# A change to a kernel

A Trainium2 kernel in raw Bass. Each change is traced through the code before it is run; then its result is given, and at the end why.

## The inputs

From the reference program:

~~~python
D_MODEL = 1024
BATCH = 1
SEQ = 256
DEPTH = 2
CHUNK = 64
N_MIXERS = 2
N_ATTN_LAYERS = (DEPTH + 1) // 2
N_REC_LAYERS = DEPTH // 2
N_HEADS = 16
HEAD_DIM = D_MODEL // N_HEADS
LEFT_CHUNKS = 8
BAND_CHUNKS = LEFT_CHUNKS + 1
BAND = BAND_CHUNKS * CHUNK
MAX_REL_DIST = 128
N_REL = 2 * MAX_REL_DIST + 1
NEG_INF = -1e30
D_RNN = D_MODEL
N_RG_BLOCKS = 8
RG_BLOCK = D_RNN // N_RG_BLOCKS
CONV_WIDTH = 4
RG_C = 8.0
D_FF = 4 * D_MODEL
RMS_EPS = 1e-6
N_A = DEPTH // 2
N_B = DEPTH - N_A
PLE_DIM = 256
RWKV_HEAD = 64
RWKV_HEADS = D_MODEL // RWKV_HEAD
DECAY_LORA = 64
ICLR_LORA = 64
GN_EPS = 64e-5
DIFF_HEAD = 64
DIFF_HEADS = D_MODEL // (2 * DIFF_HEAD)
ROPE_DIMS = DIFF_HEAD // 4
ROPE_THETA = 500000.0
Q_BLOCK = 128
NORM_EPS = 1e-6
SUBLN_EPS = 1e-5
_drawn_inputs = setup_inputs
def setup_inputs(seed=0):
    out = dict(first_inputs(seed))
    for name, value in second_inputs(seed + 1).items():
        if name != "x":
            out[name + "_2"] = value
    return out
def setup_inputs(seed=0):
    import zlib
    import numpy as np
    out = dict(_drawn_inputs(seed))
    spreads = {}
    factors = {'rec_b_ga': 8.0,
     'rec_b_gx': 8.0,
     'norm_post_2': 3.445,
     'a_lnx_g_2': 4.387,
     'a_lnx_b_2': 3.594,
     'kv_norm_2': 4.99,
     'b_subln_2': 6.981,
     'ple_norm_2': 3.707}
    for name, (base, spread) in spreads.items():
        noise = np.random.default_rng([zlib.crc32(name.encode()), seed]).standard_normal(out[name].shape)
        drawn = base * np.exp(spread * noise) if base else spread * noise
        out[name] = jnp.asarray(drawn.astype(out[name].dtype))
    for name, factor in factors.items():
        out[name] = (out[name] * factor).astype(out[name].dtype)
    return out
~~~

## The kernel

This version passes the check below. Parts that the changes do not touch are left out, as marked.

~~~python
from contextlib import ExitStack
import numpy as np
import concourse.bass as bass
from concourse import mybir
ALU = mybir.AluOpType
ACT = mybir.ActivationFunctionType
F32 = mybir.dt.float32
F32R = mybir.dt.float32r
AX = mybir.AxisListType
P = 128
SEQ, D, DFF = 256, 1024, 4096
NT, KT = SEQ // P, D // P
HALF = 512
HEADS, HD = 16, 64
EPS = 1e-6
# ... lines 16 to 18 left out
W_RKVG, W_OUT_A, W_PLE0, W_KV, W_QG, W_OUT_B, W_PLE1, W_TILES = 47, 55, 57, 60, 64, 68, 70, 73
# ... lines 20 to 23 left out
COLS = ["norm_mix0", "norm_mix1", "norm_mlp0", "norm_mlp1", "b_in_x", "b_in_y", "conv_w0", "conv_w1", "conv_w2",
        "conv_w3", "conv_b", "b_ga", "b_gx", "a_param", "norm_pre0", "norm_pre1", "kv_norm",
        "mu0", "mu1", "mu2", "mu3", "mu4", "mu5"]
ROWS = ["b_o", "norm_final", "w0", "a0", "k_k", "k_a", "r_k", "lnx_g", "lnx_b", "norm_post0", "ple_norm0",
# ... lines 28 to 35 left out
def shape_constants():
# ... lines 37 to 54 left out
    put("cos", np.cos(tok.astype(np.float64)))
    put("sin", np.sin(tok.astype(np.float64)))
# ... lines 57 to 63 stand in the diff
        def sem(name):
            return ctx.enter_context(nc.semaphore(name))
# ... lines 66 to 70 left out
        arena = sb("arena", [P, ARENA])
# ... lines 72 to 76 left out
        psum = ctx.enter_context(nc.psum_tensor("psum", [P, 8, HALF], F32))
        def C(name):
            a, n = CONSTS[name]
            return con[:, a:a + n]
        ident = C("ident")
        def c8(name):
            return col[:, COLS.index(name), :]
# ... lines 84 to 89 left out
        def view(off, *dims):
            n = int(np.prod(dims))
            assert off + n <= ARENA, (off, dims)
            return shaped(arena[:, off:off + n], dims)
# ... lines 94 to 109 left out
        S = 2048
# ... lines 111 to 118 left out
        stat_sum, stat_var, stat_root, rstd_ready = sem("stat_sum"), sem("stat_var"), sem("stat_root"), sem("rstd_ready")
        h_ready = sem("h_ready")
        tp_filled = sem("tp_filled")
        tp_act, tp_dve = sem("tp_act"), sem("tp_dve")
# ... lines 123 to 129 stand in the diff
        for _i in range(T_H8 + 1):
# ... lines 131 to 137 left out
        def bank_out(eng, g):
            if ACT_BANKS[g + 1]:
                eng.wait_ge(tp_act, ACT_BANKS[g + 1])
            if DVE_BANKS[g + 1]:
                eng.wait_ge(tp_dve, DVE_BANKS[g + 1])
        def pe_transposes(pe, inst, src):
            for b in range(4):
                g = 4 * inst + b
                if PREVIOUS[g] is not None:
                    bank_out(pe, PREVIOUS[g])
                for j in range(2):
                    for t in range(NT):
                        ins = nc.tensor.transpose(psum[:, BANK_OF[g], (2 * j + t) * P:(2 * j + t + 1) * P],
                                                  src[:, t, (2 * b + j) * P:(2 * b + j + 1) * P], ident)
                ins.then_inc(tp_filled, 1)
        def filling(g):
            return psum[:, BANK_OF[g], :].rearrange("p (j t) -> p j t", j=2)
        def evacuate(eng, inst, b, dst, gain=None):
            g = 4 * inst + b
            eng.wait_ge(tp_filled, g + 1)
            on_act = b % 2 == 0
            assert on_act == (eng is engines["act"])
            if gain is None:
                dd = dst[:, 2 * b:2 * b + 2, :]
                ins = nc.scalar.copy(dd, filling(g)) if on_act else nc.vector.tensor_copy(dd, filling(g))
            else:
                for j in range(2):
                    k = 2 * b + j
                    if on_act:
                        ins = nc.scalar.activation(dst[:, k, :], filling(g)[:, j, :], ACT.Copy, scale=gain[:, k:k + 1])
                    else:
                        ins = nc.vector.tensor_scalar(dst[:, k, :], filling(g)[:, j, :], gain[:, k:k + 1], None, ALU.mult)
            ins.then_inc(tp_act if on_act else tp_dve, 1)
# ... lines 171 to 197 left out
        def evacuated(eng, inst):
            bank_out(eng, 4 * inst + 3)
# ... lines 200 to 208 left out
        xn_ready, pad_zero, decay_ready, decay_part, m2_ready, m_ready, g_ready = (
            sem(n) for n in ("xn_ready", "pad_zero", "decay_ready", "decay_part", "m2_ready", "m_ready", "g_ready"))
        lor_landed, lam_landed = sem("lor_landed"), sem("lam_landed")
        mix_ready, lora_filled, lora_out, lora2_filled, lora2_read, sig_ready, cum_filled, cum_prev, decays, last_filled, last_read = (
            sem(n) for n in ("mix_ready", "lora_filled", "lora_out", "lora2_filled", "lora2_read", "sig_ready",
                             "cum_filled", "cum_prev", "decays", "last_filled", "last_read"))
# ... lines 215 to 221 stand in the diff
            sem(n) for n in ("state_filled", "state_ready", "ys_filled", "y_sq", "y_var", "y_root", "y_ready",
# ... lines 223 to 248 left out
        def used(eng, n):
            used_piece(eng, 4 * n + 3)
# ... lines 251 to 259 left out
        def pe_chunk(pe, n, c, lhs, banks_free, ready=None):
            for i in range(4):
                m = 4 * n + i
                piece_ready(pe, m)
                if ready is not None:
                    ready(i)
                if i == 0 and banks_free is not None:
                    banks_free(pe, c)
                for t in range(NT):
                    tt = slice(t * P, (t + 1) * P)
                    for j in range(2):
                        k = 2 * i + j
                        if n in PLAIN:
                            pairs = ((lhs[:, k, tt], raw(m, 2, HALF)[:, j, :]),)
                        else:
                            pairs = parts([x_[:, k, tt] for x_ in lhs], (high(m, 2, HALF)[:, j, :], low(m, 2, HALF)[:, j, :]))
                        for q, (a, b) in enumerate(pairs):
                            ins = nc.tensor.matmul(psum[:, 2 * (c % 2) + t, :], a, b, start=(k == 0 and q == 0),
                                                   stop=(k == KT - 1 and q == len(pairs) - 1))
                ins.then_inc(piece_used, 1)
# ... lines 280 to 296 left out
        vN, kap, bet, kN = (view(i * S, NT, D) for i in (0, 1, 2, 3))
        Pd, Pi, Pp, aN, rN = (view(i * S, NT, D) for i in (4, 5, 6, 7, 8))
        gN, tmp1, tmp2, sg = view(9 * S, NT, D), view(9 * S, NT, D), view(10 * S, NT, D), view(11 * S, NT, D)
        yN = rN
        KR = view(4 * S, KT, 2, SEQ)
        bT, khT = view(6 * S, KT, SEQ), view(7 * S, KT, SEQ)
# ... lines 303 to 309 stand in the diff
        WORK = 23040
        MN = view(10 * S, KT, 5, 64)
# ... lines 312 to 319 left out
        xg = view(9 * S, KT, SEQ)
        bonus_v = row[:, 0:2, :]
        bon = little(32).rearrange("p (t h) -> p t h", t=NT)
        pc = little(32).rearrange("p (f g) -> p f g", f=KT)
        nrm = [[little(16).rearrange("p (t h) -> p t h", t=NT) for _ in range(2)] for _ in range(2)]
        mu_y, vr_y, rt_y, rs_y = (little(32).rearrange("p (t h) -> p t h", t=NT) for _ in range(4))
# ... lines 326 to 332 stand in the diff
# ... lines 333 to 436 left out
# ... lines 437 to 450 stand in the diff
                if m == 9:
                    sp.dma_start(spread, bass.AP(relt.tensor, 0, [[0, P], [1, HEADS * 384]])).then_inc(spread_stored, 16)
# ... lines 453 to 461 stand in the diff
            def low_until(until):
                for m in range(made[0], until):
                    if m // 4 not in PLAIN:
                        pool.wait_ge(high_made, SPLITS[m] + 1)
                        nc.gpsimd.tensor_tensor(low(m), raw(m), read(high(m)), ALU.subtract).then_inc(low_made, 1)
                made[0] = until
            def load_row(r):
# ... lines 469 to 485 stand in the diff
            pool.wait_ge(decays, 3)
# ... lines 487 to 497 left out
            load_row(9)
            pool.wait_ge(proj_act, 4)
# ... lines 500 to 505 stand in the diff
                    nc.gpsimd.tensor_tensor(U[b][:, :, 0, :], U[b][:, :, 1, :], ident.unsqueeze(1).broadcast_to([P, 4, P]),
                                            ALU.add).then_inc(core_pool[b], 1)
            for q in range(2):
                pool.wait_ge(xg_high, q + 1)
# ... lines 510 to 521 stand in the diff
            n = 5
            for i, (a, count) in enumerate(((kD, 2), (qD, 6))):
# ... lines 524 to 533 left out
                nc.gpsimd.tensor_tensor(x1, rt[0], rt[1], ALU.subtract)
# ... lines 535 to 540 stand in the diff
        @block.scalar
        def _(act):
            engines["act"] = act
            steps = [0]
            def settle(ins):
                steps[0] += 1
                ins.then_inc(act_step, 1)
                act.wait_ge(act_step, steps[0])
            def moments(i, src=h):
                for t in range(NT):
                    ins = nc.scalar.activation(junk_at(i)[:, t, :], src[:, t, :], ACT.Square, accum_out=ss[:, 2 * i + t:2 * i + t + 1])
                ins.then_inc(stat_sum, 1)
# ... lines 553 to 559 stand in the diff
# ... lines 560 to 568 left out
# ... lines 569 to 574 stand in the diff
                act.wait_ge(rstd_ready, 1)
                nc.scalar.activation(dst[:, 0, half * HALF:(half + 1) * HALF], psum[:, 2 * (c % 2), :], ACT.Copy,
                                     scale=rstd[:, 0:1]).then_inc(qkv_act, 1)
# ... lines 578 to 586 stand in the diff
            act.wait_ge(decay_part, 1)
            nc.scalar.activation(spt[1], spt[0], ACT.Exp, scale=-1.0).then_inc(decay_part, 1)
# ... lines 589 to 594 stand in the diff
# ... lines 595 to 626 left out
            for q in range(2):
                act.wait_ge(o_ready, 5 + q)
                u = slice(4 * q, 4 * q + 4)
# ... lines 630 to 678 stand in the diff
# ... lines 679 to 709 left out
            nc.scalar.activation(rt_y, vr_y, ACT.Sqrt).then_inc(y_root, 1)
            for j in range(2):
# ... lines 712 to 717 stand in the diff
                    used(act, first + c)
                    nc.scalar.copy(yo[:, :, c * HALF:(c + 1) * HALF], pair_out(c)).then_inc(yo_act, 1)
                act.wait_ge(yo_act, 2 * e_n + 2)
                moments(i, yo)
            def embed(i, tile, e_n, T):
# ... lines 723 to 728 left out
                for c in range(2):
                    split_for(tile + 1 + c)
                    used(act, tile + 1 + c)
                    nc.scalar.activation(ge[:, :, c * HALF:(c + 1) * HALF], pair_out(c), ACT.Sigmoid).then_inc(gate_act, 1)
                act.wait_ge(ge_ready, 2 * e_n + 2)
# ... lines 734 to 740 stand in the diff
            act.wait_ge(lam_sum, 1)
            nc.scalar.activation(lame, lams, ACT.Exp).then_inc(lam_exp, 1)
# ... lines 743 to 773 left out
            for g in range(2):
                act.wait_ge(pv_done, HEADS + 4 * g + 4)
                dst = oD[:, :, g * HALF:(g + 1) * HALF].rearrange("p t (h d) -> p h t d", d=P)
                src = psum[:, 2 * g:2 * g + 2, :].rearrange("p b (h t d) -> p (b h) t d", h=2, t=NT)
                ins = nc.scalar.copy(dst, src)
            settle(ins)
            nc.scalar.activation(oD2, oD, ACT.Square).then_inc(o_sq, 1)
            act.wait_ge(o_var, 1)
# ... lines 782 to 787 stand in the diff
            engines["dve"] = dve
            steps = [0]
            def settle(ins):
                steps[0] += 1
                ins.then_inc(dve_step, 1)
                dve.wait_ge(dve_step, steps[0])
            def rms(i, n=D, eps=EPS):
                dve.wait_ge(stat_sum, i + 1)
                nc.vector.tensor_scalar(var[:, 2 * i:2 * i + 2], ss[:, 2 * i:2 * i + 2], 1.0 / n, eps, ALU.mult,
                                        ALU.add).then_inc(stat_var, 1)
                dve.wait_ge(stat_root, i + 1)
                nc.vector.reciprocal(rstd[:, 2 * i:2 * i + 2], root[:, 2 * i:2 * i + 2]).then_inc(rstd_ready, 1)
                dve.wait_ge(rstd_ready, i + 1)
            def residual(first, chunks=2):
                for c in range(chunks):
                    used(dve, first + c)
                    for t in range(NT):
                        part = h[:, t, c * HALF:(c + 1) * HALF]
                        ins = nc.vector.tensor_tensor(part, psum[:, 2 * (c % 2) + t, :], part, ALU.add)
                ins.then_inc(h_ready, 1)
# ... lines 808 to 813 stand in the diff
                                        rstd[:, 1:2], None, ALU.mult).then_inc(qkv_dve, 1)
# ... lines 815 to 820 stand in the diff
# ... lines 821 to 829 left out
                if hh >= 6 and hh % 4 == 2:
# ... lines 831 to 836 stand in the diff
# ... lines 837 to 849 left out
            settle(nc.vector.tensor_tensor(spt[3], spt[3], spt[4], ALU.add))
# ... lines 851 to 856 stand in the diff
                ins.then_inc(xn_ready, 1)
            def row_of(name):
                r = ROWS.index(name)
                dve.wait_ge(row_landed[r % 5], 16 * (r // 5 + 1))
                return row[:, r % 5, :]
# ... lines 862 to 903 left out
            for q in range(2):
# ... lines 905 to 913 left out
# ... lines 914 to 959 stand in the diff
# ... lines 960 to 974 left out
                settle(nc.vector.reciprocal(nrm[j][1], nrm[j][1]))
# ... lines 976 to 986 stand in the diff
                nc.vector.tensor_tensor(rN[:, :, hl], pr, Pd[:, :, hl], ALU.mult)
                nc.vector.tensor_tensor(tmp1[:, :, hl], pr, kN[:, :, hl], ALU.mult).then_inc(proj_dve, 1)
# ... lines 989 to 992 left out
            mix(5)
# ... lines 994 to 999 stand in the diff
# ... lines 1000 to 1007 left out
                        elif s_ == 1:
                            src = psum[:, B:B + 2, 0:256].rearrange("p h (t n) -> p h t n", t=2)
# ... lines 1010 to 1062 left out
            dve.wait_ge(bv_ready, 1)
# ... lines 1064 to 1069 stand in the diff
                for t in range(NT):
# ... lines 1071 to 1075 left out
            def embed_dve(i, e_n, T, name):
# ... lines 1077 to 1081 left out
                    nc.vector.tensor_tensor(ge[:, :, hl], ge[:, :, hl], eN[:, :, hl], ALU.mult).then_inc(ge_ready, 1)
# ... lines 1083 to 1091 stand in the diff
            settle(nc.vector.tensor_tensor(lamp, lv[:, :, 0, :], lv[:, :, 1, :], ALU.mult))
# ... lines 1093 to 1141 left out
            dve.wait_ge(kv_act, 8)
# ... lines 1143 to 1148 stand in the diff
        def _(pe):
# ... lines 1150 to 1155 stand in the diff
                    pe.wait_ge(qkv_dve, c - 1)
            pe_linear(pe, W_QKV, 6, xT2, qkv_free, transposed(pe, T_H0))
            pe.wait_ge(qkv_act, 6)
            pe.wait_ge(qkv_dve, 6)
# ... lines 1160 to 1165 stand in the diff
                        pe.wait_ge(sc_read, hh - 1)
# ... lines 1167 to 1186 left out
                    nc.tensor.matmul(o[:, 1], pt[:, 128:256], v[:, 1], start=False, stop=True).then_inc(pv_done, 1)
# ... lines 1188 to 1196 stand in the diff
# ... lines 1197 to 1211 left out
            for i in range(4):
                pe.wait_ge(x_read, i + 1)
                for j in range(2):
# ... lines 1215 to 1276 stand in the diff
# ... lines 1277 to 1383 left out
# ... lines 1384 to 1389 stand in the diff
# ... lines 1390 to 1400 left out
# ... lines 1401 to 1407 stand in the diff
# ... lines 1408 to 1443 left out
# ... lines 1444 to 1449 stand in the diff
# ... lines 1450 to 1464 left out
        half = f("ple_w_2")[i].reshape(2, P, D).transpose(1, 0, 2).reshape(P, 2048)
# ... lines 1466 to 1480 left out
# ... lines 1481 to 1487 stand in the diff
# ... lines 1488 to 1499 left out
    b_in, cw, mu = f("rec_b_in")[0], f("rec_conv_w")[0], f("a_mu_2")[0]
# ... lines 1501 to 1505 left out
    cols = np.stack([col(vals[n]) for n in COLS], 1)
# ... lines 1507 to 1511 left out
    rows = np.stack([rv[n] for n in ROWS])
    rel = f("attn_rel_bias")[0][:, ::-1]
    relt = np.concatenate([rel[:, :1]] * 127 + [rel], 1)
    lora1 = np.stack([f(n)[0].reshape(KT, P, 64).transpose(1, 0, 2) for n in ("a_w1_2", "a_a1_2")], 1)
    lora2 = np.stack([f(n)[0] for n in ("a_w2_2", "a_a2_2")], 1)
    pT = f("p_2")[:, 0].transpose(0, 2, 1).reshape(2, 2, P, SEQ).transpose(2, 0, 1, 3)
    lam = f("b_lambda_2")[0].reshape(1, 256)
# ... lines 1519 to 1531 left out
~~~

## The check

Each version is built for the chip and then run in the instruction-level simulator with its race detector on. The run must end, and the outputs must be finite and agree with the reference within bounds. A version can fail by a data race, a semaphore race, a deadlock, NaN or inf, wrong values, a read of memory that it has not written, or a refusal by the build. The simulator fills memory that was never written with NaN and refuses most reads of bytes that still belong to an earlier tile. The race detector takes semaphore waits and drains, with what follows from them, as order. Queue order serves between TensorE's matmuls and transposes, except in the row-tile case below; on another engine it does not order a compute instruction's write after an earlier compute instruction's read, whatever the distance. It also counts as data races, when nothing orders them, two engines on one PSUM bank and 32-partition quadrant, reads included; two matmuls from different row tiles of one tiling mode into one bank and quadrant; and two Pool instructions in which different Q7 cores both read or both write the same 16 partitions, the cores being counted from each operand's start partition. A wait on an engine's compute instruction covers its earlier compute instructions. Most reads of SBUF or PSUM bytes last written under another tensor's name are refused, padding included.

## Change 1, to the kernel above

~~~diff
--- before.py
+++ after.py
@@ -57,7 +57,7 @@
     put("eye2", (i[:, None] % 64) == np.arange(64)[None, :])
     put("last", np.stack([i == 63, i == 127], 1))
     return c
-def build(nc, x, w, cols, rows, consts, relt, lora1, lora2, pT, lam, out):
+def build(nc, x, w, cols, rows, consts, relt, lora1, lora2, pT, lam, out, upto=99, dump=None):
     with ExitStack() as ctx:
         def sb(name, shape):
             return ctx.enter_context(nc.sbuf_tensor(name, shape, F32))
@@ -123,7 +123,7 @@
         out_stored = sem("out_stored")
         N_STATS = 12
         ss, var, root, rstd = little(2 * N_STATS), little(2 * N_STATS), little(2 * N_STATS), little(2 * N_STATS)
-        (T_H0, T_Q, T_K, T_O, T_H1, T_N2, T_H3, T_N5, T_KAP, T_RH, T_BET, T_KH, T_YA, T_H6, T_H7, T_KB, T_QB, T_OB,
+        (T_H0, T_Q, T_K, T_O, T_H1, T_N2, T_H3, T_N5, T_BET, T_KAP, T_RH, T_KH, T_YA, T_H6, T_H7, T_KB, T_QB, T_OB,
          T_H8) = range(19)
         SPLIT_T = {T_H0, T_O, T_H1, T_N2, T_H3, T_YA, T_H6, T_H7, T_OB, T_H8}
         BANK_OF, ACT_BANKS, DVE_BANKS, PREVIOUS, _last = [], [0], [0], [], {}
@@ -215,7 +215,7 @@
         proj_act, proj_dve, kk_raw, kk_sq, kk_var, kk_root, kk_unit, k_ready, beta_kap, khat, bonus = (
             sem(n) for n in ("proj_act", "proj_dve", "kk_raw", "kk_sq", "kk_var", "kk_root", "kk_unit", "k_ready",
                              "beta_kap", "khat", "bonus"))
-        xg_high, xg_low = sem("xg_high"), sem("xg_low")
+        xg_high, xg_low, hg_ready = sem("xg_high"), sem("xg_low"), sem("hg_ready")
         core_filled, core_dve, core_act, core_pool = ([sem(f"{n}{b}") for b in range(2)] for n in
                                                       ("core_filled", "core_dve", "core_act", "core_pool"))
         state_filled, state_ready, ys_filled, y_sq, y_var, y_root, y_ready, bv_ready, y_cent = (
@@ -303,7 +303,7 @@
         xTs = view(XT, KT, SEQ + 1)
         dT = view(14 * S, KT, SEQ)
         xm = [view(13 * S, KT, SEQ), view(12 * S, KT, SEQ)]
-        xn5 = view(13 * S, NT, D)
+        xn5 = view(4 * S, NT, D)
         lora2_sb = view(8 * S, 2, D)
         lora1_sb = view(9 * S, 2, KT, 64)
         lt = view(10 * S, 2, SEQ)
@@ -326,7 +326,10 @@
         yo, eN, ge = view(3 * S, NT, D), view(4 * S, NT, D), view(5 * S, NT, D)
         posted = view(6 * S, NT, D)
         pT_sb = view(7 * S, 2, SEQ)
-        MIX = [4, 5, 1, 0, 2, 3]
+        MIXES = ["k", "w", "a", "v", "r", "g"]
+        MU = {"r": 0, "k": 1, "v": 2, "g": 3, "w": 4, "a": 5}
+        mixture = {"k": xm[0], "w": view(4 * S, KT, SEQ), "a": view(5 * S, KT, SEQ), "v": xm[1], "r": xm[0], "g": xg}
+        hg = view(2 * S, NT, D)
         DVE_AT = {s_: i for i, s_ in enumerate(["x0", "x1", "x2", "x3", 1, 2, 3, 4, 5, 6, 7, 8, 9, 11])}
         ACT_AT = {s_: i for i, s_ in enumerate([2, 3, 4, 6, 8, 10, 11])}
         PE_AT = {s_: i for i, s_ in enumerate(["x0", "x1", "x2", "x3"] + list(range(1, 12)))}
@@ -437,14 +440,14 @@
         def ODD_EVEN(inst):
             return [0, 2], [1, 3]
         AHEAD = 6
-        TF = [(T_KAP, KR[:, :, 0, :]), (T_RH, KR[:, :, 1, :]), (T_BET, bT), (T_KH, khT)]
+        TF = [(T_BET, bT), (T_KAP, KR[:, :, 0, :]), (T_RH, KR[:, :, 1, :]), (T_KH, khT)]
         block = ctx.enter_context(nc.Block())
         @block.sync
         def _(sp):
             sp.dma_start(h[:, :, :], x.rearrange("(t p) d -> p t d", p=P)).then_inc(x_landed, 16)
             sp.dma_start(con[:, :], consts).then_inc(par_landed, 16)
             sp.dma_start(col[:, :, :], cols).then_inc(par_landed, 16)
-            for m in range(4 * W_TILES):
+            for m in range(4 * (W_TILES if upto > 90 else {1: 0, 2: 6, 3: 8, 4: 24, 5: 31, 6: 47, 7: 47, 8: 55, 9: 55, 10: 57, 11: 60, 12: 70}[upto])):
                 if m >= RING:
                     used_piece(sp, m - RING)
                 sp.dma_start(ring[:, m % RING, :], w[m]).then_inc(piece_landed[m % RING], 16)
@@ -453,9 +456,20 @@
                 if m == 17:
                     sp.wait_ge(spread_stored, 16)
                     sp.dma_start(bias[:, :, 0:256], bass.AP(spread.tensor, 127, [[HEADS * 384 - 1, P], [384, HEADS], [1, 256]])).then_inc(bias_ready, 16)
-            sp.wait_ge(h_ready, 9)
-            sp.dma_start(out.rearrange("(t p) d -> p t d", p=P), h[:, :, :]).then_inc(out_stored, 16)
-            sp.wait_ge(out_stored, 16)
+            if upto < 90:
+                sp.wait_ge(h_ready, {1: 0, 2: 0, 3: 1, 4: 2, 5: 3, 6: 4, 7: 5, 8: 5, 9: 5, 10: 6, 11: 7, 12: 8}[upto])
+                if upto == 8:
+                    sp.wait_ge(proj_act, 6)
+                if upto == 9:
+                    sp.wait_ge(y_ready, 1)
+                evacuated(sp, {1: T_H0, 2: T_K, 3: T_O, 4: T_H1, 5: T_N2, 6: T_H3, 7: T_H3, 8: T_KH, 9: T_KH, 10: T_YA, 11: T_H6, 12: T_OB}[upto])
+                src = h[:, :, :] if dump is None else dump(view)
+                sp.dma_start(out.rearrange("(t p) d -> p t d", p=P), src).then_inc(out_stored, 16)
+                sp.wait_ge(out_stored, 16)
+            else:
+                sp.wait_ge(h_ready, 9)
+                sp.dma_start(out.rearrange("(t p) d -> p t d", p=P), h[:, :, :]).then_inc(out_stored, 16)
+                sp.wait_ge(out_stored, 16)
         @block.gpsimd
         def _(pool):
             made = [0]
@@ -469,17 +483,22 @@
                 pool.dma_start(row[:, r % 5, :], bass.AP(rows.tensor, r * D, [[0, P], [1, D]])).then_inc(row_landed[r % 5], 16)
             for r in range(5):
                 load_row(r)
+            if upto == 1:
+                return
             low_until(20)
             pool.wait_ge(bias_ready, 16)
             nc.gpsimd.memset(bias[0:64, :, 192:256], -1e30).then_inc(pool_step, 1)
             pool.wait_ge(pool_step, 1)
             nc.gpsimd.tensor_copy(bias[:, :, 256:384], bias[:, :, 128:256]).then_inc(mask_set, 1)
-            low_until(4 * W_RKVG)
-            pool.wait_ge(h_ready, 5)
-            load_row(5)
-            load_row(6)
+            low_until(4 * (W_RKVG if upto > 5 else {2: 6, 3: 8, 4: 24, 5: 31}[upto]))
+            if upto < 8:
+                return
+            pool.wait_ge(h_ready, 3)
             pool.dma_start(lora1_sb, lora1).then_inc(lor_landed, 16)
             pool.dma_start(lora2_sb[0:64], lora2).then_inc(lor_landed, 16)
+            load_row(5)
+            pool.wait_ge(hg_ready, 1)
+            load_row(6)
             pool.wait_ge(lora2_read, 2)
             load_row(7)
             load_row(8)
@@ -500,6 +519,8 @@
             pool.wait_ge(bonus, 2)
             nc.gpsimd.tensor_tensor(bonus_v.rearrange("p t (h d) -> p t h d", d=HD), vN.rearrange("p t (h d) -> p t h d", d=HD),
                                     bon.unsqueeze(3).broadcast_to([P, NT, HEADS, HD]), ALU.mult).then_inc(bv_ready, 1)
+            if upto == 8:
+                return
             for pp in range(4):
                 for b in range(2):
                     core_wait(pool, core_dve, DVE_AT, pp, b, "x3")
@@ -510,12 +531,19 @@
                 u = slice(4 * q, 4 * q + 4)
                 nc.gpsimd.tensor_tensor(XBL[:, u, :], xg[:, u, :], read(XBH[:, u, :]), ALU.subtract).then_inc(xg_low, 1)
                 low_until(4 * W_RKVG + 26 + 6 * q)
+            if upto == 9:
+                return
             low_until(4 * W_PLE0)
             used(pool, W_RKVG + 7)
             pool.dma_start(pT_sb, pT[:, 0]).then_inc(lor_landed, 16)
             pool.wait_ge(y_ready, 1)
             for r in range(10, 14):
                 load_row(r)
+            if upto == 10:
+                return
+            if upto == 11:
+                low_until(4 * W_KV)
+                return
             pool.dma_start(lamb, bass.AP(lam.tensor, 0, [[0, P], [64, 4], [1, 64]])).then_inc(lam_landed, 16)
             cosb = C("cos").rearrange("p (t f) -> p t f", t=NT).unsqueeze(2).broadcast_to([P, NT, 16, 8])
             sinb = C("sin").rearrange("p (t f) -> p t f", t=NT).unsqueeze(2).broadcast_to([P, NT, 16, 8])
@@ -535,6 +563,8 @@
                 nc.gpsimd.tensor_tensor(x2, rt[2], rt[3], ALU.add).then_inc(roped, 1)
                 pool.wait_ge(roped, i + 1)
             low_until(4 * W_PLE1)
+            if upto == 12:
+                return
             pool.wait_ge(od_ready, 1)
             pool.dma_start(pT_sb, pT[:, 1]).then_inc(lor_landed, 16)
             low_until(4 * W_TILES)
@@ -553,7 +583,7 @@
                 act.wait_ge(stat_var, i + 1)
                 nc.scalar.activation(root[:, 2 * i:2 * i + 2], var[:, 2 * i:2 * i + 2], ACT.Sqrt).then_inc(stat_root, 1)
             made = [0]
-            LAST = 4 * W_TILES
+            LAST = 4 * (W_TILES if upto > 90 else {1: 0, 2: 6, 3: 8, 4: 24, 5: 31, 6: 47, 7: 47, 8: 55, 9: 55, 10: 57, 11: 60, 12: 70}[upto])
             def split_until(until):
                 for m in range(made[0], min(until, LAST)):
                     if m // 4 not in PLAIN:
@@ -569,6 +599,8 @@
             evacuate_high(act, T_H0, (XH, c8("norm_mix0")))
             split_until(4)
             moments(0)
+            if upto == 1:
+                return
             for c, (dst, half) in enumerate(QKV):
                 split_for(W_QKV + c)
                 used(act, W_QKV + c)
@@ -578,9 +610,13 @@
             for inst, dst in ((T_Q, qT), (T_K, kT)):
                 for b in (0, 2):
                     evacuate(act, inst, b, dst)
+            if upto == 2:
+                return
             attention_act(act, split_until)
             evacuate_high(act, T_O, (XH, None))
             split_for(W_O + 1)
+            if upto == 3:
+                return
             act.wait_ge(h_ready, 1)
             evacuate_high(act, T_H1, (XH, c8("norm_mlp0")))
             moments(1)
@@ -589,6 +625,8 @@
             act.wait_ge(decay_part, 3)
             nc.scalar.activation(spt[3], spt[2], ACT.Ln).then_inc(decay_part, 1)
             mlp_act(act, 0, split_until)
+            if upto == 4:
+                return
             act.wait_ge(h_ready, 2)
             moments(2)
             evacuate_high(act, T_N2, (XH, c8("norm_mix1")))
@@ -630,49 +668,67 @@
                 nc.scalar.copy(xT2[0][:, u, :], og[:, u, :]).then_inc(og_high, 1)
                 split_until(4 * W_RO + 8)
             split_for(W_RO + 1)
+            if upto == 5:
+                return
             act.wait_ge(h_ready, 3)
             evacuate_high(act, T_H3, (XH, c8("norm_mlp1")))
             moments(3)
             mlp_act(act, 1, split_until)
+            if upto == 6:
+                return
             act.wait_ge(h_ready, 4)
-            moments(4)
-            act.wait_ge(h_ready, 5)
-            moments(5)
+            for i, src in ((4, h), (5, hg)):
+                if i == 5:
+                    act.wait_ge(hg_ready, 1)
+                for t in range(NT):
+                    ins = nc.scalar.activation(view((i + 1) * S, NT, D)[:, t, :], src[:, t, :], ACT.Square,
+                                               accum_out=ss[:, 2 * i + t:2 * i + t + 1])
+                ins.then_inc(stat_sum, 1)
+            for i in (4, 5):
+                act.wait_ge(stat_var, i + 1)
+                nc.scalar.activation(root[:, 2 * i:2 * i + 2], var[:, 2 * i:2 * i + 2], ACT.Sqrt).then_inc(stat_root, 1)
+            if upto == 7:
+                return
             for b in ODD_EVEN(T_N5)[0]:
                 evacuate(act, T_N5, b, xTs[:, :, 1:SEQ + 1], c8("norm_pre0"))
-            act.wait_ge(lora_filled, 1)
-            nc.scalar.activation(lt[0:64, 0, :], psum[0:64, 4, 0:SEQ], ACT.Tanh).then_inc(lora_out, 1)
-            act.wait_ge(lora_filled, 2)
-            nc.scalar.copy(lt[0:64, 1, :], psum[0:64, 5, 0:SEQ]).then_inc(lora_out, 1)
-            act.wait_ge(lora2_read, 1)
-            nc.scalar.activation(sg, sg, ACT.Sigmoid).then_inc(sig_ready, 1)
-            act.wait_ge(lora2_read, 2)
-            nc.scalar.activation(aN, aN, ACT.Sigmoid).then_inc(sig_ready, 1)
-            act.wait_ge(cum_prev, 1)
-            cum = psum[:, 0:4, :].rearrange("p (t q) n -> p t (q n)", t=NT)
-            CD = float(np.exp(-0.5))
-            nc.scalar.activation(Pd, cum, ACT.Exp, scale=-CD).then_inc(decays, 1)
-            nc.scalar.activation(Pi, cum, ACT.Exp, scale=CD).then_inc(decays, 1)
-            nc.scalar.activation(Pp, Pp, ACT.Exp, scale=-CD).then_inc(decays, 1)
             def pair_out(c):
                 return psum[:, 2 * (c % 2):2 * (c % 2) + 2, :]
-            for j in range(2):
-                used(act, W_RKVG + j)
-                nc.scalar.copy(kN[:, :, j * HALF:(j + 1) * HALF], pair_out(j)).then_inc(proj_act, 1)
-            act.wait_ge(last_filled, 1)
-            nc.scalar.copy(pc.rearrange("p f g -> p (f g)"), psum[:, 4, 0:32]).then_inc(last_read, 1)
-            for j in range(2):
+            def projected(c, dst):
+                used(act, W_RKVG + c)
+                nc.scalar.copy(dst[:, :, (c % 2) * HALF:(c % 2 + 1) * HALF], pair_out(c)).then_inc(proj_act, 1)
+            def key_norm(j):
                 hl = slice(j * HALF, (j + 1) * HALF)
                 act.wait_ge(kk_raw, j + 1)
                 nc.scalar.activation(tmp1[:, :, hl], kap[:, :, hl], ACT.Square).then_inc(kk_sq, 1)
                 act.wait_ge(kk_var, j + 1)
                 nc.scalar.activation(nrm[j][1], nrm[j][0], ACT.Sqrt).then_inc(kk_root, 1)
-            for j in range(2):
-                used(act, W_RKVG + 4 + j)
-                nc.scalar.copy(vN[:, :, j * HALF:(j + 1) * HALF], pair_out(j)).then_inc(proj_act, 1)
+            projected(0, kN)
+            act.wait_ge(lora_filled, 1)
+            nc.scalar.activation(lt[0:64, 0, :], psum[0:64, 4, 0:SEQ], ACT.Tanh).then_inc(lora_out, 1)
+            act.wait_ge(lora_filled, 2)
+            nc.scalar.copy(lt[0:64, 1, :], psum[0:64, 5, 0:SEQ]).then_inc(lora_out, 1)
+            projected(1, kN)
+            act.wait_ge(lora2_read, 1)
+            nc.scalar.activation(sg, sg, ACT.Sigmoid).then_inc(sig_ready, 1)
+            projected(2, vN)
+            act.wait_ge(lora2_read, 2)
+            nc.scalar.activation(aN, aN, ACT.Sigmoid).then_inc(sig_ready, 1)
+            key_norm(0)
+            projected(3, vN)
+            act.wait_ge(cum_prev, 1)
+            cum = psum[:, 4:8, :].rearrange("p (t q) n -> p t (q n)", t=NT)
+            CD = float(np.exp(-0.5))
+            nc.scalar.activation(Pd, cum, ACT.Exp, scale=-CD).then_inc(decays, 1)
+            nc.scalar.activation(Pi, cum, ACT.Exp, scale=CD).then_inc(decays, 1)
+            nc.scalar.activation(Pp, Pp, ACT.Exp, scale=-CD).then_inc(decays, 1)
+            act.wait_ge(last_filled, 1)
+            nc.scalar.copy(pc.rearrange("p f g -> p (f g)"), psum[:, 4, 0:32]).then_inc(last_read, 1)
+            key_norm(1)
             for inst, dst in TF:
                 for b in ODD_EVEN(inst)[0]:
                     evacuate(act, inst, b, dst)
+            if upto == 8:
+                return
             for pp in range(4):
                 for s_ in (2, 3, 4, 6, 8, 10, 11):
                     for b in range(2):
@@ -712,6 +768,8 @@
                 split_for(W_RKVG + 6 + j)
                 used(act, W_RKVG + 6 + j)
                 nc.scalar.activation(gN[:, :, j * HALF:(j + 1) * HALF], pair_out(j), ACT.Silu).then_inc(proj_act, 1)
+            if upto == 9:
+                return
             def out_norm(i, first, e_n, T, ready):
                 for c in range(2):
                     split_for(first + c)
@@ -734,7 +792,11 @@
                 moments(i, ge)
             evacuate_high(act, T_YA, (XH, None))
             out_norm(6, W_OUT_A, 0, None, None)
+            if upto == 10:
+                return
             embed(7, W_PLE0, 0, T_H6)
+            if upto == 11:
+                return
             act.wait_ge(h_ready, 7)
             evacuate_high(act, T_H7, (XBH, c8("kv_norm")), (XH, c8("norm_pre1")))
             moments(8)
@@ -782,6 +844,8 @@
             nc.scalar.activation(rt_y[:, :, 0:8], vr_y[:, :, 0:8], ACT.Sqrt).then_inc(o_root, 1)
             evacuate_high(act, T_OB, (XH, None))
             out_norm(9, W_OUT_B, 1, None, None)
+            if upto == 12:
+                return
             embed(10, W_PLE1, 1, T_H8)
         @block.vector
         def _(dve):
@@ -808,6 +872,8 @@
             dve.wait_ge(par_landed, 32)
             evacuate_low(dve, T_H0, (XH, XL, c8("norm_mix0")))
             rms(0)
+            if upto == 1:
+                return
             for c, (dst, half) in enumerate(QKV):
                 used(dve, W_QKV + c)
                 nc.vector.tensor_scalar(dst[:, 1, half * HALF:(half + 1) * HALF], psum[:, 2 * (c % 2) + 1, :],
@@ -815,6 +881,8 @@
             for inst, dst in ((T_Q, qT), (T_K, kT)):
                 for b in (1, 3):
                     evacuate(dve, inst, b, dst)
+            if upto == 2:
+                return
             dve.wait_ge(mask_set, 1)
             for hh in range(HEADS + 3):
                 if hh < HEADS:
@@ -831,6 +899,8 @@
                     head_outputs(dve, settle, (hh - 6) // 4)
             evacuate_low(dve, T_O, (XH, XL, None))
             residual(W_O)
+            if upto == 3:
+                return
             evacuate_low(dve, T_H1, (XH, XL, c8("norm_mlp0")))
             rms(1)
             p_ = c8("a_param")
@@ -851,6 +921,8 @@
             nc.vector.tensor_scalar(sp8, spt[3], 8.0, None, ALU.mult)
             nc.vector.tensor_scalar(nsp8, spt[3], -8.0, None, ALU.mult).then_inc(decay_ready, 1)
             mlp_dve(dve, settle, 0, 1)
+            if upto == 4:
+                return
             def normed(dst, i):
                 for t in range(NT):
                     ins = nc.vector.tensor_scalar(dst[:, t, :], h[:, t, :], rstd[:, 2 * i + t:2 * i + t + 1], None, ALU.mult)
@@ -914,46 +986,73 @@
                 nc.vector.tensor_tensor(og[:, u, :], hs[:, u, :], yg[:, u, :], ALU.mult).then_inc(o_ready, 1)
             og_low_part(1)
             residual(W_RO)
+            if upto == 5:
+                return
             evacuate_low(dve, T_H3, (XH, XL, c8("norm_mlp1")))
             rms(3)
             mlp_dve(dve, settle, 1, 3)
+            if upto == 6:
+                return
+            nf = row_of("norm_final")
+            dve.wait_ge(h_ready, 4)
+            for t in range(NT):
+                ins = nc.vector.tensor_tensor(hg[:, t, :], h[:, t, :], nf, ALU.mult)
+            ins.then_inc(hg_ready, 1)
             rms(4)
-            nf = row_of("norm_final")
+            r4, r5, r45 = rstd[:, 8:10], rstd[:, 10:12], var[:, 8:10]
+            dve.wait_ge(stat_sum, 6)
+            settle(nc.vector.tensor_tensor(r45, r4, r4, ALU.mult))
+            settle(nc.vector.tensor_tensor(r45, r45, ss[:, 10:12], ALU.mult))
+            nc.vector.tensor_scalar(var[:, 10:12], r45, 1.0 / D, EPS, ALU.mult, ALU.add).then_inc(stat_var, 1)
+            dve.wait_ge(stat_root, 6)
+            nc.vector.reciprocal(r5, root[:, 10:12]).then_inc(rstd_ready, 1)
+            dve.wait_ge(rstd_ready, 6)
+            settle(nc.vector.tensor_tensor(r45, r4, r5, ALU.mult))
+            if upto == 7:
+                for t in range(NT):
+                    ins = nc.vector.tensor_scalar(h[:, t, :], hg[:, t, :], r4[:, t:t + 1], None, ALU.mult)
+                ins.then_inc(h_ready, 1)
+                return
             for t in range(NT):
-                ins = nc.vector.scalar_tensor_tensor(out=h[:, t, :], in0=h[:, t, :], scalar=rstd[:, 8 + t:9 + t], in1=nf,
-                                                     op0=ALU.mult, op1=ALU.mult)
-            ins.then_inc(h_ready, 1)
-            dve.wait_ge(h_ready, 5)
-            rms(5)
-            normed(xn5, 5)
-            nc.vector.memset(xTs[:, :, 0:1], 0.0)
-            for b in ODD_EVEN(T_N5)[1]:
-                evacuate(dve, T_N5, b, xTs[:, :, 1:SEQ + 1], c8("norm_pre0"))
-            evacuated(dve, T_N5)
-            settle(nc.vector.tensor_tensor(dT, xTs[:, :, 0:SEQ], xTs[:, :, 1:SEQ + 1], ALU.subtract))
+                ins = nc.vector.tensor_scalar(xn5[:, t, :], hg[:, t, :], r45[:, t:t + 1], None, ALU.mult)
+            ins.then_inc(xn_ready, 1)
+            settle(nc.vector.memset(xTs[:, :, 0:1], 0.0))
             def mix(i):
-                if i in (2, 3):
-                    dve.wait_ge(lora_filled, i - 1)
-                if i == 4:
+                name = MIXES[i]
+                if name == "r":
                     used(dve, W_RKVG + 1)
-                if i == 5:
+                if name == "g":
                     dve.wait_ge(bonus, 2)
-                dst = xg if i == 5 else xm[i % 2]
                 for k in range(KT):
-                    ins = nc.vector.scalar_tensor_tensor(out=dst[:, k, :], in0=dT[:, k, :],
-                                                         scalar=c8(f"mu{MIX[i]}")[:, k:k + 1],
+                    if i == 0 and k % 2 == 0:
+                        b = k // 2
+                        if b in ODD_EVEN(T_N5)[1]:
+                            evacuate(dve, T_N5, b, xTs[:, :, 1:SEQ + 1], c8("norm_pre0"))
+                        bank_out(dve, 4 * T_N5 + b)
+                        settle(nc.vector.tensor_tensor(dT[:, k:k + 2, :], xTs[:, k:k + 2, 0:SEQ], xTs[:, k:k + 2, 1:SEQ + 1],
+                                                       ALU.subtract))
+                    ins = nc.vector.scalar_tensor_tensor(out=mixture[name][:, k, :], in0=dT[:, k, :],
+                                                         scalar=c8(f"mu{MU[name]}")[:, k:k + 1],
                                                          in1=xTs[:, k, 1:SEQ + 1], op0=ALU.mult, op1=ALU.add)
-                ins.then_inc(mix_ready, 1)
+                    if k % 2 == 1:
+                        ins.then_inc(mix_ready, 1)
             mix(0)
             mix(1)
-            four_banks = psum[:, 0:4, :].rearrange("p (t q) n -> p t (q n)", t=NT)
+            mix(2)
+            for t in range(NT):
+                ins = nc.vector.tensor_scalar(h[:, t, :], hg[:, t, :], r4[:, t:t + 1], None, ALU.mult)
+            ins.then_inc(h_ready, 1)
+            mix(3)
+            four_banks = psum[:, 4:8, :].rearrange("p (t q) n -> p t (q n)", t=NT)
             for i, (dst, name) in enumerate(((sg, "w0"), (aN, "a0"))):
                 r_ = row_of(name)
                 dve.wait_ge(lora2_filled, i + 1)
                 nc.vector.tensor_tensor(dst, four_banks, r_.unsqueeze(1).broadcast_to([P, NT, D]), ALU.add).then_inc(lora2_read, 1)
-                mix(2 + i)
-            dve.wait_ge(cum_filled, 1)
-            nc.vector.tensor_tensor(Pp, four_banks, sg, ALU.subtract).then_inc(cum_prev, 1)
+                if i == 0:
+                    mix(4)
+            def previous_sums():
+                dve.wait_ge(cum_filled, 1)
+                nc.vector.tensor_tensor(Pp, four_banks, sg, ALU.subtract).then_inc(cum_prev, 1)
             for j in range(2):
                 hl = slice(j * HALF, (j + 1) * HALF)
                 over = lambda r_: r_[:, hl].unsqueeze(1).broadcast_to([P, NT, HALF])
@@ -976,11 +1075,11 @@
                 dve.wait_ge(kk_raw, j + 1)
                 nc.vector.tensor_tensor(heads(kap), heads(kap), per_head(nrm[j][1]), ALU.mult).then_inc(kk_unit, 1)
                 if j == 0:
-                    mix(4)
+                    previous_sums()
             for j in range(2):
                 hl = slice(j * HALF, (j + 1) * HALF)
                 heads = lambda a: a[:, :, hl].rearrange("p t (h d) -> p t h d", d=HD)
-                used(dve, W_RKVG + 2 + j)
+                used(dve, W_RKVG + 4 + j)
                 pr = psum[:, 2 * j:2 * j + 2, :]
                 dve.wait_ge(decays, 3)
                 dve.wait_ge(k_ready, j + 1)
@@ -994,6 +1093,8 @@
             for inst, dst in TF:
                 for b in ODD_EVEN(inst)[1]:
                     evacuate(dve, inst, b, dst)
+            if upto == 8:
+                return
             for pp in range(4):
                 for s_ in ("x0", "x1", "x2", "x3", 1, 2, 3, 4, 5, 6, 7, 8, 9, 11):
                     for b in range(2):
@@ -1064,6 +1165,8 @@
             settle(nc.vector.tensor_tensor(yN, yN, bonus_v, ALU.add))
             dve.wait_ge(proj_act, 6)
             nc.vector.tensor_tensor(yN, yN, gN, ALU.mult).then_inc(y_ready, 1)
+            if upto == 9:
+                return
             def add_normed(i, src, name):
                 rms(i)
                 g_ = row_of(name)
@@ -1083,9 +1186,13 @@
                 add_normed(i, ge, name)
             evacuate_low(dve, T_YA, (XH, XL, None))
             add_normed(6, yo, "norm_post0")
+            if upto == 10:
+                return
             dve.wait_ge(h_ready, 6)
             embed_dve(7, 0, T_H6, "ple_norm0")
             dve.wait_ge(h_ready, 7)
+            if upto == 11:
+                return
             evacuate_low(dve, T_H7, (XBH, XBL, c8("kv_norm")), (XH, XL, c8("norm_pre1")))
             dve.wait_ge(lam_landed, 16)
             lv = lamb.rearrange("p (a b) d -> p a b d", b=2)
@@ -1143,6 +1250,8 @@
             nc.vector.tensor_tensor(oD, oD, gD, ALU.mult).then_inc(od_ready, 1)
             evacuate_low(dve, T_OB, (XH, XL, None))
             add_normed(9, yo, "norm_post1")
+            if upto == 12:
+                return
             dve.wait_ge(h_ready, 8)
             embed_dve(10, 1, T_H8, "ple_norm1")
         @block.tensor
@@ -1150,6 +1259,8 @@
             pe.wait_ge(par_landed, 32)
             pe.wait_ge(x_landed, 16)
             pe_transposes(pe, T_H0, h)
+            if upto == 1:
+                return
             def qkv_free(pe, c):
                 if c >= 2:
                     pe.wait_ge(qkv_act, c - 1)
@@ -1160,6 +1271,8 @@
             pe_transposes(pe, T_Q, qn)
             pe_transposes(pe, T_K, kn)
             evacuated(pe, T_K)
+            if upto == 2:
+                return
             for hh in range(HEADS + 3):
                 if hh < HEADS:
                     if hh >= 2:
@@ -1188,9 +1301,13 @@
             pe.wait_ge(o_ready, 4)
             pe_transposes(pe, T_O, on)
             pe_linear(pe, W_O, 2, xT2, None, transposed(pe, T_O))
+            if upto == 3:
+                return
             pe.wait_ge(h_ready, 1)
             pe_transposes(pe, T_H1, h)
             mlp_pe(pe, 0, T_H1)
+            if upto == 4:
+                return
             pe.wait_ge(xn_ready, 1)
             pe_transposes(pe, T_N2, xn)
             pe.wait_ge(h_ready, 2)
@@ -1215,62 +1332,69 @@
                     pe_feature_tile(pe, 4 * W_INY + 2 * i + j, psum[:, i, j * SEQ:(j + 1) * SEQ])
             pe.wait_ge(y_read, 4)
             pe_linear(pe, W_RO, 2, xT2, None, lambda i: pe.wait_ge(og_low, i // 2 + 1))
+            if upto == 5:
+                return
             pe.wait_ge(h_ready, 3)
             pe_transposes(pe, T_H3, h)
             mlp_pe(pe, 1, T_H3)
+            if upto <= 7:
+                return
             pe.wait_ge(xn_ready, 2)
             pe_transposes(pe, T_N5, xn5)
+            def mixed(name):
+                return lambda i: pe.wait_ge(mix_ready, 4 * MIXES.index(name) + i + 1)
+            def rkv_free(pe, c):
+                if c >= 2:
+                    pe.wait_ge(proj_act, c - 1)
+            def project(name, c):
+                pe_chunk(pe, W_RKVG + c, c, mixture[name], rkv_free, mixed(name) if c % 2 == 0 else None)
+            def decay_banks(i):
+                for t in range(NT):
+                    for half in range(2):
+                        ins = nc.tensor.matmul(psum[:, 4 + 2 * t + half, :], lt[0:64, i, t * P:(t + 1) * P],
+                                               lora2_sb[0:64, i, half * HALF:(half + 1) * HALF], start=True, stop=True)
+                ins.then_inc(lora2_filled, 1)
+            project("k", 0)
             pe.wait_ge(lor_landed, 32)
-            for i in range(2):
-                pe.wait_ge(mix_ready, i + 1)
+            evacuated(pe, T_N5)
+            for i, name in enumerate(("w", "a")):
+                mixed(name)(3)
                 for k in range(KT):
-                    ins = nc.tensor.matmul(psum[0:64, 4 + i, 0:SEQ], lora1_sb[:, i, k, :], xm[i][:, k, :],
+                    ins = nc.tensor.matmul(psum[0:64, 4 + i, 0:SEQ], lora1_sb[:, i, k, :], mixture[name][:, k, :],
                                            start=(k == 0), stop=(k == KT - 1))
                 ins.then_inc(lora_filled, 1)
-            for i in range(2):
-                pe.wait_ge(lora_out, i + 1)
-                if i == 1:
-                    pe.wait_ge(lora2_read, 1)
-                for t in range(NT):
-                    for half in range(2):
-                        ins = nc.tensor.matmul(psum[:, 2 * t + half, :], lt[0:64, i, t * P:(t + 1) * P],
-                                               lora2_sb[0:64, i, half * HALF:(half + 1) * HALF], start=True, stop=True)
-                ins.then_inc(lora2_filled, 1)
+            project("k", 1)
+            pe.wait_ge(lora_out, 2)
+            decay_banks(0)
+            project("v", 2)
+            pe.wait_ge(lora2_read, 1)
+            decay_banks(1)
+            project("v", 3)
             pe.wait_ge(sig_ready, 1)
             pe.wait_ge(lora2_read, 2)
             for t in range(NT):
                 for half in range(2):
-                    ins = nc.tensor.matmul(psum[:, 2 * t + half, :], C("tri_incl"), sg[:, t, half * HALF:(half + 1) * HALF],
+                    ins = nc.tensor.matmul(psum[:, 4 + 2 * t + half, :], C("tri_incl"), sg[:, t, half * HALF:(half + 1) * HALF],
                                            start=True, stop=True)
             ins.then_inc(cum_filled, 1)
-            def rkvg_free(pe, c):
-                if c == 0:
-                    pe.wait_ge(decays, 2)
-                    pe.wait_ge(cum_prev, 1)
-                elif c in (2, 3):
-                    pe.wait_ge(proj_act, c - 1)
-                elif c in (4, 5):
-                    pe.wait_ge(proj_dve, c - 3)
-                if c % 2 == 0:
-                    pe.wait_ge(mix_ready, 3 + c // 2)
-            def project(i):
-                for c in (2 * i, 2 * i + 1):
-                    pe_chunk(pe, W_RKVG + c, c, xm[i % 2], rkvg_free)
-            project(0)
-            pe.wait_ge(decays, 1)
+            project("r", 4)
+            pe.wait_ge(decays, 2)
             for f in range(KT):
                 for t in range(NT):
                     ins = nc.tensor.matmul(psum[:, 4, 4 * f + 2 * t:4 * f + 2 * t + 2], Pd[:, t, f * P:(f + 1) * P], C("last"),
                                            start=True, stop=True)
             ins.then_inc(last_filled, 1)
-            project(1)
-            project(2)
+            project("r", 5)
             pe.wait_ge(beta_kap, 2)
+            pe_transposes(pe, T_BET, bet)
+            pe.wait_ge(proj_dve, 2)
             pe.wait_ge(khat, 2)
-            pe.wait_ge(bonus, 2)
-            for inst, src in ((T_KAP, kap), (T_RH, rN), (T_BET, bet), (T_KH, kN)):
-                pe_transposes(pe, inst, src)
+            pe_transposes(pe, T_KAP, kap)
+            pe_transposes(pe, T_RH, rN)
+            pe_transposes(pe, T_KH, kN)
             evacuated(pe, T_KH)
+            if upto == 8:
+                return
             pe.wait_ge(proj_act, 4)
             pe.wait_ge(last_read, 1)
             STEPS = ["x0", "x1", "x2", "x3"] + list(range(1, 12))
@@ -1384,6 +1508,8 @@
             for j in range(2):
                 pe_chunk(pe, W_RKVG + 6 + j, j, xTb2, None, (lambda i: pe.wait_ge(xg_low, i // 2 + 1)) if j == 0 else None)
             pe.wait_ge(y_ready, 1)
+            if upto == 9:
+                return
             def embed_pe(tile, e_n, T):
                 pe.wait_ge(lor_landed, 48 + 16 * e_n)
                 pe.wait_ge(yo_act, 2 * e_n + 2)
@@ -1401,7 +1527,11 @@
                 pe_linear(pe, tile + 1, 2, xT2, None, transposed(pe, T))
             pe_transposes(pe, T_YA, yN)
             pe_linear(pe, W_OUT_A, 2, xT2, None, transposed(pe, T_YA))
+            if upto == 10:
+                return
             embed_pe(W_PLE0, 0, T_H6)
+            if upto == 11:
+                return
             pe.wait_ge(h_ready, 7)
             pe_transposes(pe, T_H7, h)
             def kvqg_free(pe, c):
@@ -1444,6 +1574,8 @@
             pe.wait_ge(od_ready, 1)
             pe_transposes(pe, T_OB, oD)
             pe_linear(pe, W_OUT_B, 2, xT2, None, transposed(pe, T_OB))
+            if upto == 12:
+                return
             embed_pe(W_PLE1, 1, T_H8)
 def layout(inp):
     f = lambda n: np.ascontiguousarray(np.asarray(inp[n]))
@@ -1481,7 +1613,7 @@
     for c in range(2):
         cols_tile(f("rec_w_o")[0], c)
     mlp(1)
-    for j in (1, 0, 2, 3):
+    for j in (1, 2, 0, 3):
         for c in range(2):
             cols_tile(f("a_w_in_2")[0, j], c)
     for c in range(2):
~~~

### Trace

1. Hunks in order.
- Signature: adds `upto=99, dump=None`. Each later `if upto == ...: return` and each `W_TILES if upto > 90 else {...}[upto]` is guarded by it.
- Transpose numbering: T_BET moves ahead of T_KAP and T_RH, and TF follows.
- One new semaphore, `hg_ready`.
- `xn5` moves from slot 13 to slot 4 (one slot is S=2048 floats). `MIXES`, `MU` and `mixture` give k→13, w→4, a→5, v→12, r→13, g→9. `hg` is slot 2.
- Pool: the lora DMAs wait on h_ready 3 instead of 5, and load_row(6) waits on hg_ready.
- Act: two statistics run back to back with junk in slots 5 and 6, and the projection evacuations are interleaved with the lora work.
- DVE: norms fused through `hg`, per-pair mixing, decay banks moved from 0–3 to 4–7, `previous_sums` moved.
- PE: a new order, with `rkv_free`, `mixed` and `decay_banks`. The `bonus` wait is removed.
- Layout: weight order (1,0,2,3) becomes (1,2,0,3).

2. Do the stubs alter the default run? With upto=99 the conditional expressions never index the dictionaries, `upto < 90` is false and PE's `upto <= 7` is false. SP still ends on h_ready 9. These are inert.

3. Are the fused norms right?
- The old code formed h' = h·r4·nf, then its rms. Now hg = h·nf, so mean(h'²) = r4²·ss5/D.
- `r45*r45`-style steps give r4², then times `ss[:, 10:12]`, then 1/D and EPS, then r5, then r45 = r4·r5. So xn5 = hg·r45 is the old value, and h is restored as hg·r4.

4. Can the statistics deadlock or race?
- DVE increments hg_ready before rms(4). Act does moment 4 (stat_sum 5), waits hg_ready 1, does moment 5 (stat_sum 6), then takes stat_var 5 and 6 in turn. DVE waits stat_sum 5, stat_root 5, stat_sum 6, stat_root 6. No cycle.
- r45 overwrites var[8:10] after `stat_root` 5, which is Act's read. The final write of r45 follows stat_root 6, which implies DVE's own earlier read of r45 completed. Both settles cover the two multiplies.
- xn5 reads hg after stat_sum 6, which Act reached only through hg_ready, so that read-after-write is ordered.

5. The late write of h: its readers are Act's moment 4 (stat_sum 5) and DVE's own hg multiply (hg_ready, through stat_sum 6). The removed `dve.wait_ge(h_ready, 5)` guarded rms(5), which no longer reads h. The next reader is add_normed(6), behind many settles on later DVE instructions. h_ready still totals 5 here, so 6 to 9 keep their meaning.

6. Slot 4 and slot 5 reuse.
- xn5 is read by the T_N5 transposes. mix(1) writes slot 4 only after mix(0) has run `bank_out(dve, 4 * T_N5 + b)` for b=0..3, and an evacuation follows its transpose.
- Slot 5 held Act junk, ordered by stat_sum. Pd and Pi overwrite w and a after Act waited `lora_filled` 2, which is PE's last read of them.
- Pp takes slot 6 after stat_sum 6.

7. mix(0) by hand.
- k=0: bank b=0 is Act's, bank_out waits tp_act, and dT[0:2] is settled. k=1 increments mix_ready to 1.
- k=2: DVE evacuates b=1 and bank_out also waits tp_dve, so its own write is complete before dT reads it.
- k=6: b=3; k=7 brings the count to 4. Column 0 was settled by the memset.
- `mixed` gives k 1–4, w 8, a 12, v 13–16, r 17–20. DVE runs mixes 0..4 in that order, so the counts match. mix(4) overwrites slot 13 after `used(dve, W_RKVG + 1)`, the last k chunk.

8. Banks.
- k chunk 0 writes banks 0–1 while T_N5 may still be read. Are T_N5's banks elsewhere? BANK_OF is in left-out lines. pe_linear already starts banks 0–1 after only the first transposed block, so printed use is consistent with transposes in 4–7.
- The lora matmuls in banks 4 and 5 follow `evacuated(pe, T_N5)`. decay_banks(0) follows lora_out 2, decay_banks(1) follows lora2_read 1, and cum follows lora2_read 2.
- v chunk 2 waits proj_act 1, chunk 3 waits 2, r chunk 4 waits 3, chunk 5 waits 4, each freeing exactly the pair it overwrites.
- `last` into bank 4 waits decays 2. Act reaches that after cum_prev 1, so both readers are done.
- T_BET has no printed last_read wait. Act copies bank 4 before key_norm(1), so kk_root 2 follows it. kk_unit 2 follows kk_root 2, and beta_kap 2 needs the second unit key if it counts halves, as its name and value indicate; its lines are left out.

9. Engine order around the interleave.
- PE r4 needs mix r and proj_act 3. DVE mix(4) itself waits only for used W_RKVG+1, and stands behind DVE's wait for lora2_filled 1. Act's key_norm(0) needs kk_raw 1, which DVE issues after aN. Act's cum_prev needs previous_sums, which needs kk_unit for j=0, and Act has given kk_root 1 by then. PE needs decays 2 for last; Act gives that before last_filled. The circle does not close.
- Does DVE's key code depend on proj_act implying sig_ready 2, as old Act order did? Those lines are left out; any use after kk_root is covered, since Act does the aN sigmoid before key_norm(0).

10. The removed bonus wait on PE: KR and khT overwrite Pd, Pi and aN. `proj_dve` 2 and `khat` 2 precede T_KAP, and `beta_kap` 2 precedes T_BET, whose output takes Pp's slot. tmp1 is kept by mix(5)'s `dve.wait_ge(bonus, 2)`. DVE's TF evacuations come after it, and PE's core waits for `evacuated(pe, T_KH)`, so bonus is still before the core.

11. Weights and readers agree: tiles now k, v, r, g. Act evacuates 0,1→kN and 2,3→vN; DVE waits W_RKVG+4+j and reads banks 2j. g stays 6,7. proj_act totals are unchanged for Pool (4) and SP.

12. Pool's earlier DMAs.
- load_row(5) replaces b_o after h_ready 3. load_row(6) replaces norm_final after hg_ready, which rides DVE's last read of it.
- lora into slots 8 and 9 now overlaps the second MLP. Its buffers and junk_at(3) are in left-out lines. A 4096-wide hidden tensor is 8192 floats, or four slots, and high with low parts would be eight, which leaves 8 and 9 clear if placed at 0–7. Nothing printed puts an MLP buffer there.
- Later, rN takes slot 8 and tmp1 slot 9 only after lora2_filled and lora_filled.

13. Forecast: no printed fault survives. The riskiest new access that can be followed is T_BET's write of its transpose banks, ordered behind the cum reads through `pe.wait_ge(decays, 2)`. The lora DMA during the MLP is the main unseen risk and, if wrong, would be a data race. A pass is expected.

Verdict before the run: it passes the check (chance of passing: 77 in 100).

### Result

The version passed the check.

## Why change 1 passed

A near version failed with a data race:

~~~text
RaceCondition: Single-core race (core 0)
WRITE(arena) without proper synchronization with prior op READ(arena) which is DVE instruction #355, but this WRITE is only synchronized with DVE instructions through #352.
Prior Instruction I-3585 : DVE TensorTensor wait:S[k_ready]>=2 out=[dt.float32@arena_set+16896:[[32800, 128], [1024, 2], [1, 512]]] in=[dt.float32@psum_set+1024:[[4096, 128], [1, 1024]], dt.float32@arena_set+8704:[[32800, 128], [1024, 2], [1, 512]]] op=AluOpType.mult 
Current Instruction I-2285 : ACT TensorCopy wait:S[tp_filled]>=33 out=[dt.float32@arena_set+8192:[[32800, 128], [512, 2], [1, 256]]] in=[dt.float32@psum_set+3072:[[4096, 128], [1, 512]]]  update:S[tp_act]++1
~~~

From that version to this one:

~~~diff
--- before.py
+++ after.py
@@ -124,5 +124,5 @@
         N_STATS = 12
         ss, var, root, rstd = little(2 * N_STATS), little(2 * N_STATS), little(2 * N_STATS), little(2 * N_STATS)
-        (T_H0, T_Q, T_K, T_O, T_H1, T_N2, T_H3, T_N5, T_KAP, T_BET, T_RH, T_KH, T_YA, T_H6, T_H7, T_KB, T_QB, T_OB,
+        (T_H0, T_Q, T_K, T_O, T_H1, T_N2, T_H3, T_N5, T_BET, T_KAP, T_RH, T_KH, T_YA, T_H6, T_H7, T_KB, T_QB, T_OB,
          T_H8) = range(19)
         SPLIT_T = {T_H0, T_O, T_H1, T_N2, T_H3, T_YA, T_H6, T_H7, T_OB, T_H8}
@@ -441,5 +441,5 @@
             return [0, 2], [1, 3]
         AHEAD = 6
-        TF = [(T_KAP, KR[:, :, 0, :]), (T_BET, bT), (T_RH, KR[:, :, 1, :]), (T_KH, khT)]
+        TF = [(T_BET, bT), (T_KAP, KR[:, :, 0, :]), (T_RH, KR[:, :, 1, :]), (T_KH, khT)]
         block = ctx.enter_context(nc.Block())
         @block.sync
@@ -1387,9 +1387,9 @@
             project("r", 5)
             pe.wait_ge(beta_kap, 2)
-            pe_transposes(pe, T_KAP, kap)
             pe_transposes(pe, T_BET, bet)
             pe.wait_ge(proj_dve, 2)
+            pe.wait_ge(khat, 2)
+            pe_transposes(pe, T_KAP, kap)
             pe_transposes(pe, T_RH, rN)
-            pe.wait_ge(khat, 2)
             pe_transposes(pe, T_KH, kN)
             evacuated(pe, T_KH)
~~~

The easiest place to break was slot reuse. `KR = view(4 * S, KT, 2, SEQ)` covers slots 4 and 5, where `Pd` and `Pi` lie, and DVE still reads `Pd` in `nc.vector.tensor_tensor(rN[:, :, hl], pr, Pd[:, :, hl], ALU.mult)`.

The near version transposed `kap` after `pe.wait_ge(beta_kap, 2)` alone. Its message names the pair: I-3585 writes `rN` at `arena_set+16896` and reads its arena input at 8704, which is 4·2048+512, the second half of `Pd`. I-2285, waiting tp_filled 33 = 4·8+1 (T_KAP was then instance 8), writes from 8192, the first KR pair. Act was synchronized with DVE only through #352, and the read is #355.

proj_dve is raised by the multiply just after the `Pd` read, and by the check's text a wait on an engine's compute instruction covers its earlier compute instructions. Act's first KAP copy now waits tp_filled 37, so it is behind that read. The khat wait likely covers `Pi` likewise; those reads are left out.

T_BET may go first because `bT` takes slot 6, `Pp`'s, not KR's; the Pool lines that read `Pp` are left out, and the pass shows `beta_kap` 2 to be wait enough.

On a chip. No chip run of this version is shown, and a pass in the simulator leaves that open.

The trace in hindsight. The forecast was right. Step 10 decided it: "`proj_dve` 2 and `khat` 2 precede T_KAP". Step 13 instead ranked T_BET's transpose banks as riskiest; the near run broke at KR over `Pd`.

Step 3 is false in "`r45*r45`-style steps": the code multiplies `r4, r4`. Step 5 is false in "guarded rms(5), which no longer reads h": rms reads `ss`; the removed `normed(xn5, 5)` read h. Step 11 is loose in "unchanged for Pool (4) and SP": SP had no `proj_act` wait before, and its only one now is in the `upto == 8` stub.

Steps 8 (T_N5's banks, beta_kap's count), 9 (the key code) and 12 (the MLP's buffers) rested on left-out lines. The pass settles these for the simulator's check. The message also shows instance 8's first block in psum 3072/512 = bank 6.

To carry over. When transposes are reordered and their outputs are laid over buffers still being read, list for each output slot the last reader of the old contents on each engine other than PE, and check that a wait on that reader, or a later compute instruction of its engine, precedes the transpose whose evacuation overwrites it.
